# A change to a kernel

A Trainium2 kernel in raw Bass for eight cores. Each change is traced through the code before it is run; then its result is given, and at the end why.

## The inputs

From the reference program:

~~~python
D_MODEL = 2048
BATCH = 1
SEQ = 512
DEPTH = 1
DEC_BATCH = 8
DEC_SEQ = 16
PAST_LEN = 1024
CHUNK = 64
HEAD_DIM = 128
H_FOX = 8
H_BAND = 8
W_FOX = H_FOX * HEAD_DIM
W_BAND = H_BAND * HEAD_DIM
LEFT_CHUNKS = 8
BAND_CHUNKS = LEFT_CHUNKS + 1
BAND_WINDOW = LEFT_CHUNKS * CHUNK
REL_MAX = 128
Q_BLOCK = 128
N_KEYS = 128
N_EXPERTS = N_KEYS * N_KEYS
PEER_HEADS = 8
PEER_TOPK = 16
PEER_QDIM = 256
PEER_HALF = PEER_QDIM // 2
PEER_BLOCK = 128
EPS = 1e-6
FORGET_BIAS = 3.0
ADA_SCALE = 0.5
C_IN = 3 * W_FOX + H_FOX + 3 * W_BAND + 2 * D_MODEL
kernel_name = 'fox_band_peer_adaln_streaming_step'
_drawn_inputs = setup_inputs
def setup_inputs(seed: int = 0) -> dict:
    key = jax.random.key(seed)
    ks = jax.random.split(key, 24)
    nrm = lambda k, shape, s: jax.random.normal(k, shape, jnp.float32) * s
    band_len = min(BAND_WINDOW, PAST_LEN)
    return {
        'x_prompt': nrm(ks[0], (BATCH, SEQ, D_MODEL), 1.0),
        'x_sample': nrm(ks[1], (DEC_BATCH, DEC_SEQ, D_MODEL), 1.0),
        'c_prompt': nrm(ks[2], (BATCH, D_MODEL), 1.0),
        'c_sample': nrm(ks[3], (DEC_BATCH, D_MODEL), 1.0),
        'cache_fox_k': nrm(ks[4], (DEPTH, DEC_BATCH, PAST_LEN, H_FOX, HEAD_DIM), 1.0),
        'cache_fox_v': nrm(ks[5], (DEPTH, DEC_BATCH, PAST_LEN, H_FOX, HEAD_DIM), 1.0),
        'cache_fox_logf': jax.nn.log_sigmoid(FORGET_BIAS + nrm(ks[6], (DEPTH, DEC_BATCH, PAST_LEN, H_FOX), 1.0)),
        'cache_band_k': nrm(ks[7], (DEPTH, DEC_BATCH, band_len, H_BAND, HEAD_DIM), 1.0),
        'cache_band_v': nrm(ks[8], (DEPTH, DEC_BATCH, band_len, H_BAND, HEAD_DIM), 1.0),
        'w_ada': nrm(ks[9], (DEPTH, D_MODEL, 6 * D_MODEL), ADA_SCALE * D_MODEL ** -0.5),
        'b_ada': nrm(ks[10], (DEPTH, 6 * D_MODEL), 0.01),
        'norm_mix': 1.0 + nrm(ks[11], (DEPTH, D_MODEL), 0.01),
        'norm_ffn': 1.0 + nrm(ks[12], (DEPTH, D_MODEL), 0.01),
        'w_in': nrm(ks[13], (DEPTH, D_MODEL, C_IN), D_MODEL ** -0.5),
        'b_forget': FORGET_BIAS + nrm(ks[14], (DEPTH, H_FOX), 0.5),
        'rel_bias': nrm(ks[15], (DEPTH, H_BAND, 2 * REL_MAX + 1), 0.5),
        'w_branch_fox': nrm(ks[16], (DEPTH, W_FOX, D_MODEL), W_FOX ** -0.5),
        'w_branch_band': nrm(ks[17], (DEPTH, W_BAND, D_MODEL), W_BAND ** -0.5),
        'w_out': nrm(ks[18], (DEPTH, D_MODEL, D_MODEL), D_MODEL ** -0.5),
        'w_query': nrm(ks[19], (DEPTH, D_MODEL, PEER_HEADS * PEER_QDIM), D_MODEL ** -0.5),
        'sub_keys': nrm(ks[20], (DEPTH, PEER_HEADS, 2, N_KEYS, PEER_HALF), PEER_HALF ** -0.5),
        'expert_u': nrm(ks[21], (DEPTH, N_EXPERTS, D_MODEL), D_MODEL ** -0.5),
        'expert_v': nrm(ks[22], (DEPTH, N_EXPERTS, D_MODEL), 1.0),
        'norm_final': 1.0 + nrm(ks[23], (D_MODEL,), 0.01),
    }
def setup_inputs(seed=0):
    import zlib
    import numpy as np
    out = dict(_drawn_inputs(seed))
    spreads = {}
    factors = {'cache_fox_logf': 13.344,
     'cache_band_k': 2.686,
     'norm_mix': 5.972,
     'norm_ffn': 11.108,
     'rel_bias': 2.801,
     'norm_final': 33.128}
    for name, (base, spread) in spreads.items():
        noise = np.random.default_rng([zlib.crc32(name.encode()), seed]).standard_normal(out[name].shape)
        drawn = base * np.exp(spread * noise) if base else spread * noise
        out[name] = __import__('jax').numpy.asarray(drawn.astype(out[name].dtype))
    for name, factor in factors.items():
        out[name] = (out[name] * factor).astype(out[name].dtype)
    return out
~~~

## The kernel

This version passes the check below. Parts that the changes do not touch are left out, as marked.

~~~python
from contextlib import ExitStack
import numpy as np
import concourse.bass as bass
from concourse import mybir
F32 = mybir.dt.float32
F32R = mybir.dt.float32r
U32 = mybir.dt.uint32
ALU = mybir.AluOpType
ACT = mybir.ActivationFunctionType
AX = mybir.AxisListType
P = 128
CORES = 8
D = 2048
DC = D // P
TP = 512
NB, TS = 8, 16
CH = TP // CORES
OWN = TS + CH
T = TS + TP
HALF = T // 2
H, HD = 8, 128
PAIRS = H // 2
PW = 2 * TS
PAST, BW = 1024, 512
REL = 128
QUAD = 32
WIDE = 512
NBLK = D // WIDE
QK_SCALE = HD ** -0.5
EPS = 1e-6
NEG = -1e30
LOWEST = -3e38
NKEY, TOPK = 128, 16
NEXP = NKEY * NKEY
ADA_BLOCKS = 6 * NBLK
ADA_FIRST = 2 * NBLK
ADA_LATE = ADA_BLOCKS - 2
ADA_ORDER = [half * NBLK + j for j in range(NBLK) for half in (1, 0)] + list(range(ADA_FIRST, ADA_BLOCKS))
CHUNKS = DC // NBLK
PARTS = 4
QUERIES = 4
TILE = 1024
KPT = TILE // WIDE
HEAD = 2 * P
HEAD_TILES = DC * HEAD // TILE
RAW, SPLIT = 8, 3
AHEAD = 3
RING = 6
GROUPS = 4
PER_GROUP = OWN // GROUPS
class Chip:
    def __init__(self, nc, ctx):
        self.nc, self.ctx = nc, ctx
        self.psum = ctx.enter_context(nc.psum_tensor("psum", [P, 8 * WIDE], F32))
        self.out_ready = self.sem("out_ready")
        self.out_read = self.sem("out_read")
        self.filled = 0
        self.emptied = 0
        self.products = 0
        self.full_at = []
    def sb(self, name, shape, dt=F32, ctx=None):
        return (ctx or self.ctx).enter_context(self.nc.sbuf_tensor(name, shape, dt))
    def sem(self, name):
        return self.nc.alloc_semaphore(name=name)
    def bank(self, b, n=1):
        return self.psum[:, b * WIDE:(b + n) * WIDE]
    def slot(self, u):
        return self.bank(2 * (u % 2)), self.bank(2 * (u % 2) + 1)
    def take_slot(self, pe):
        u = self.filled
        self.filled += 1
        if u >= 2:
            pe.wait_ge(self.out_read, u - 1)
        return self.slot(u)
    def count_fill(self):
        self.products += 1
        self.full_at.append((self.out_ready, self.products))
    def full_slot(self, dve):
        u = self.emptied
        self.emptied += 1
        dve.wait_ge(*self.full_at[u])
        return self.slot(u)
class WeightStream:
# ... lines 84 to 104 left out
    def open_splits(self, ctx):
        self.hi, self.lo = ([self.c.sb(f"weight_{half}{s}", [P, TILE], F32R, ctx) for s in range(SPLIT)] for half in ("hi", "lo"))
    def ready_splits(self, wholes, splits, extra, reach):
        until = splits
        while until < min(splits + extra, len(self.split_at)) and self.split_at[until] < wholes + splits + reach:
            until += 1
        return until
    def load(self, sp, until):
        while self.issued < min(until, len(self.plan)):
            n = self.issued
            if n >= RAW:
                before = n - RAW
                kind = self.plan[before][0]
                if kind == "whole":
                    sp.wait_ge(self.whole_used, self.count[before] + 1)
                else:
                    sp.wait_ge(self.divided[kind], self.cut[before] + 1)
            sp.dma_start(self.raw[:, n % RAW], self.plan[n][1]).then_inc(self.loaded[n % RAW], 16)
            self.issued += 1
    def round(self, act, until):
        while self.cut_hi < until:
            j = self.cut_hi
            n = self.split_at[j]
            self.cut_hi += 1
            act.wait_ge(self.loaded[n % RAW], 16 * (n // RAW + 1))
            if j >= SPLIT:
                act.wait_ge(self.split_used, j - SPLIT + 1)
            act.activation(self.hi[j % SPLIT][:], self.raw[:, n % RAW], ACT.Copy).then_inc(self.rounded, 1)
    def subtract(self, eng, who, until):
        while self.cut_lo[who] < until:
            j = self.cut_lo[who]
            n = self.split_at[j]
            self.cut_lo[who] += 1
            if self.plan[n][0] != who:
                continue
            eng.wait_ge(self.rounded, j + 1)
            eng.tensor_tensor(self.lo[j % SPLIT][:], self.raw[:, n % RAW], self.hi[j % SPLIT][:].bitcast(F32),
                              ALU.subtract).then_inc(self.divided[who], 1)
    def next_split(self, pe):
        j = self.used_split
        n = self.split_at[j]
        self.used_split += 1
        pe.wait_ge(self.divided[self.plan[n][0]], self.cut[n] + 1)
        return self.hi[j % SPLIT], self.lo[j % SPLIT]
    def next_whole(self, pe):
        n = self.whole_at[self.used_whole]
        self.used_whole += 1
        pe.wait_ge(self.loaded[n % RAW], 16 * (n // RAW + 1))
        return self.raw[:, n % RAW]
def load_consts(c, inp, names):
    k = {n: c.sb(f"const_{n}", list(inp[n].shape)) for n in names}
    at = 0
    for name, width in FIRST:
        k[name] = k["first"][:, at:at + width]
        at += width
    return k
class Ada:
    def __init__(self, c, ws, k):
        self.c, self.ws, self.k = c, ws, k
        self.cond_act = k["cond"]
        self.rows = [c.sb(f"ada_rows{b}", [P, WIDE]) for b in range(2)]
        self.features = c.sb("ada_features", [P, ADA_FIRST * 4, 2])
        self.staged = c.sb("ada_staged", [OWN, WIDE])
        self.dram = c.nc.dram_tensor("ada_tokens", [ADA_BLOCKS - ADA_FIRST, OWN, WIDE], F32, kind="Internal").ap()
        self.rows_ready, self.cond_ready = c.sem("ada_rows_ready"), c.sem("cond_ready")
        self.stored = c.sem("ada_stored")
    def multiply_tile(self, pe, n, i):
        bank = self.c.bank(4 + n % 2)
        if i == 0 and n >= 2:
            pe.wait_ge(self.rows_ready, n - 1)
        if i == 2 and n >= ADA_FIRST:
            m = n - ADA_FIRST
            pick = self.k["ident"][0:ADA_BLOCKS - ADA_FIRST, m:m + 1].broadcast_to([ADA_BLOCKS - ADA_FIRST, QUAD])
            pe.matmul(bank[0:QUAD, :], pick, self.k["b_late"][:], start=False, stop=False, skip_group_check=True)
        w = self.ws.next_whole(pe)
        for kk in range(KPT):
            chunk = i * KPT + kk
            q = (chunk + (n >= ADA_FIRST and chunk >= 4)) % 4
            mm = pe.matmul(bank[q * QUAD:(q + 1) * QUAD, :], self.cond_act[:, chunk, :], w[:, kk * WIDE:(kk + 1) * WIDE],
                           start=(chunk < 4), stop=(chunk >= DC - 4), skip_group_check=True)
        mm.then_inc(self.ws.whole_used, 1)
    def multiply(self, pe, n):
        for i in range(WIDE_TILES):
            self.multiply_tile(pe, n, i)
    def copy(self, dve, n):
        dve.wait_ge(self.ws.whole_used, self.last_tile[n] + 1)
        if n >= 2:
            dve.wait_ge(*self.c.full_at[self.turned_slot[n - 2]])
        dve.tensor_copy(self.rows[n % 2][:], self.c.bank(4 + n % 2)).then_inc(self.rows_ready, 1)
    def turn(self, pe, n):
        c = self.c
        a, _ = c.take_slot(pe)
        pe.wait_ge(self.rows_ready, n + 1)
        if n < ADA_FIRST:
            for f in range(4):
                mm = pe.matmul(a[:, f * 2:(f + 1) * 2], self.rows[n % 2][:, f * P:(f + 1) * P],
                               self.k["add_features"][:], start=True, stop=True)
        else:
            mm = pe.matmul(a[0:OWN, :], self.k["add_tokens"][:], self.rows[n % 2][:], start=True, stop=True)
        mm.then_inc(c.out_ready, 1)
        c.count_fill()
    def keep(self, dve, n):
        c = self.c
        self.turned_slot[n] = c.emptied
        a, _ = c.full_slot(dve)
        if n < ADA_FIRST:
            at = slice(4 * ADA_ORDER[n], 4 * ADA_ORDER[n] + 4)
            op = dve.tensor_tensor(self.features[:, at, :], a[:, 0:8].rearrange("p (f c) -> p f c", c=2),
                                   self.k["b_first"][:, at].unsqueeze(2).broadcast_to([P, 4, 2]), ALU.add)
        else:
            m = n - ADA_FIRST
            if n >= ADA_LATE:
                dve.tensor_copy(self.late[:, m * WIDE:(m + 1) * WIDE], a[0:OWN, :]).then_inc(c.out_read, 1)
                return
            if m:
                dve.wait_ge(self.stored, 16 * m)
            op = dve.tensor_copy(self.staged[:], a[0:OWN, :])
        op.then_inc(c.out_read, 1)
    def store(self, act, n, read):
        m = n - ADA_FIRST
        act.wait_ge(self.c.out_read, read)
        act.dma_start(self.dram[m], self.staged[:]).then_inc(self.stored, 16)
def wide_tile(ws, pe, out, x_hi, x_lo, i, tiles):
    w_hi, w_lo = ws.next_split(pe)
    for kk in range(KPT):
        chunk, at = i * KPT + kk, slice(kk * WIDE, (kk + 1) * WIDE)
        pe.matmul(out, x_hi(chunk), w_hi[:, at], start=(chunk == 0), stop=False, skip_group_check=True)
        pe.matmul(out, x_hi(chunk), w_lo[:, at], start=False, stop=False, skip_group_check=True)
        mm = pe.matmul(out, x_lo(chunk), w_hi[:, at], start=False, stop=(chunk == tiles * KPT - 1), skip_group_check=True)
    mm.then_inc(ws.split_used, 1)
def whole_product(ws, pe, out, x, tiles, second_half=None):
    for i in range(tiles):
        if second_half and i == tiles // 2:
            pe.wait_ge(*second_half)
        w = ws.next_whole(pe)
        for kk in range(KPT):
            chunk = i * KPT + kk
            mm = pe.matmul(out, x(chunk), w[:, kk * WIDE:(kk + 1) * WIDE], start=(chunk == 0),
                           stop=(chunk == tiles * KPT - 1), skip_group_check=True)
        mm.then_inc(ws.whole_used, 1)
    return ws.whole_used, ws.used_whole
def narrow_product(ws, pe, out, x_hi, x_lo):
    kt = TILE // P
    for i in range(DC // kt):
        w_hi, w_lo = ws.next_split(pe)
        for kk in range(kt):
            chunk, at = i * kt + kk, slice(kk * P, (kk + 1) * P)
            for j, (w, x) in enumerate(((w_hi, x_hi), (w_hi, x_lo), (w_lo, x_hi))):
                for h in range(2):
                    mm = pe.matmul(out[h][:, 0:HALF], w[:, at], x[:, chunk, h * HALF:(h + 1) * HALF],
                                   start=(chunk == 0 and j == 0), stop=(chunk == DC - 1 and j == 2))
        mm.then_inc(ws.split_used, 1)
    ws.c.full_at.append((ws.split_used, ws.used_split))
# ... lines 258 to 274 left out
WIDE_TILES = DC // KPT
# ... lines 276 to 290 left out
    ada = [(n, i) for n in range(ADA_FIRST, ADA_LATE) for i in range(WIDE_TILES)]
    wide = [(b, i) for b in range(QUERIES + 2 * NBLK) for i in range(WIDE_TILES)]
    turns, stores = [], []
    def some_ada(count):
        steps.extend(stores)
        stores.clear()
        for n in turns:
            steps.append(("ada_turn", n))
            stores.append(("ada_store", n))
        turns.clear()
        for n, i in ada[:count]:
            steps.append(("ada", n, i))
            if i == WIDE_TILES - 1:
                turns.append(n)
        del ada[:count]
    def some_wide(count):
        for b, i in wide[:count]:
            steps.append(("wide", b, i))
            if i == WIDE_TILES - 1:
                stores.append(("query_turn", b) if b < QUERIES else ("gate_store", b - QUERIES))
        del wide[:count]
# ... lines 312 to 319 left out
    for step in (("forget",), ("forget_turn",), ("forget_sum",), ("scores", 0), ("turn_v", 0), ("turn", 0), ("values", 0), ("pad", 0)):
        steps.append(step)
        if step[0] in ("forget", "forget_turn", "scores", "turn_v"):
# ... lines 323 to 344 left out
    for step in (("scores", last), ("turn_v", last), ("turn", last), ("s_scores", 1), ("values", last), ("s_vrows", 1),
                 ("s_turn", 1), ("s_values", 1), ("s_back", 1)):
# ... lines 347 to 351 left out
def tiles_of_step(step):
    return {"kv": 2, "ada": 1, "wide": 1, "part": 1}.get(
        step[0], (8, 4)[step[1]] if step[0] in ("s_scores", "s_values") else 0)
def earlier_splits(plan):
    moved, passed = [], []
    for tile in plan:
        at = len(moved)
        if tile[0] != "whole":
            while at and len(moved) - at < AHEAD and moved[at - 1][0] == "whole" and passed[at - 1] < SPLIT - 1:
                at -= 1
                passed[at] += 1
        moved.insert(at, tile)
        passed.insert(at, 0)
    return moved
# ... lines 366 to 369 left out
    for step in steps:
        n = tiles_of_step(step)
        if step[0] in ("ada", "s_scores", "s_values"):
# ... lines 373 to 380 left out
def mix_stage(c, inp, ws, ada, k, y_t, gate_rows, proj, logf_out):
# ... lines 382 to 384 left out
    with ExitStack() as tmp:
        sb = lambda name, shape, dt=F32: c.sb(name, shape, dt, tmp)
# ... lines 387 to 401 left out
        bias = cum[:, 2:4, :]
# ... lines 403 to 406 left out
        staged = sb("gate_staged", [OWN, WIDE])
# ... lines 408 to 433 left out
        bias_in = [c.sem(f"band_bias_in{b}") for b in range(2)]
        kv_stored = [c.sem(f"kv_stored{b}") for b in range(2)]
        L = [n + TS for n in past]
        emptied, u = {}, c.emptied + 1
        for step in steps:
# ... lines 439 to 445 left out
        with nc.Block() as block:
            @block.sync
            def _(sp):
                sp.dma_start(k["cond"][:], inp["cond"]).then_inc(cond_in, 16)
                for q in range(4):
                    sp.dma_start(x[:, 4 * q:4 * q + 4, :], inp["x_features"][:, 4 * q:4 * q + 4, :]).then_inc(x_in[q], 16)
                ws.load(sp, ws.mix_from + RAW)
            @block.gpsimd
            def _(pool):
                for step in steps:
                    if step[0] == "norm":
                        for i in range(step[1] * CHUNKS, (step[1] + 1) * CHUNKS, 2):
                            pool.wait_ge(hi, i + 1)
                            pool.tensor_tensor(xm_lo[:, i, :], value[:, i % 4, :], xm_hi[:, i, :].bitcast(F32),
                                               ALU.subtract).then_inc(lo_pool, 1)
                    elif step == ("part", NBLK - 1, PARTS - 1):
                        pool.wait_ge(lo_dve, DC // 2)
                        pool.wait_ge(lo_pool, DC // 2)
                        pool.wait_ge(forget_parts, NBLK)
                        pool.memset(q_pad, 0.0).then_inc(zeroed, 1)
                    ws.subtract(pool, "pool", limits[step][0])
            @block.tensor
            def _(pe):
# ... lines 469 to 472 left out
                for i in range(DC):
                    pe.wait_ge(squared["dve" if i % 2 else "act"], i // 2 + 1)
                    for h in range(2):
                        mm = pe.matmul(sums[h][:, 0:HALF], k["ones"][:], value[:, i % 4, h * HALF:(h + 1) * HALF],
# ... lines 477 to 480 left out
                for step in steps:
                    name = step[0]
                    if name == "part":
                        j, u = step[1], step[2]
                        if step[1:] == (NBLK - 1, 0):
                            pe.wait_ge(later_in, 16 * len(LATER))
                        if u == 0:
                            pe.wait_ge(lo_pool, (j + 1) * CHUNKS // 2)
# ... lines 489 to 595 left out
                    elif name == "s_scores":
# ... lines 597 to 600 left out
                        pe.wait_ge(exped, place[step])
                        pe.wait_ge(c.out_read, kv_slot[PAIRS - 1] if r == 0 else kv_slot[2 * PAIRS - 1])
                        q_flat = q_pad.rearrange("p h n -> p (h n)")
                        def stationary(h):
                            return q_flat[:, h * P + h // 2 * PW:h * P + (h // 2 + 1) * PW]
# ... lines 606 to 639 left out
                    elif name == "s_turn":
# ... lines 641 to 648 left out
                        a, _ = c.take_slot(pe)
                        pe.transpose(a[0:TS, 0:P], s_prob[:, past[r]:L[r]], k["ident"][:]).then_inc(c.out_ready, 1)
                        c.count_fill()
                        probs["s", r] = c.filled
# ... lines 653 to 676 left out
            def _(act):
# ... lines 678 to 693 left out
                for step in steps:
# ... lines 695 to 697 left out
                    if name == "norm":
                        act.wait_ge(mult_ready, step[1] + 1)
                        for i in range(step[1] * CHUNKS, (step[1] + 1) * CHUNKS):
# ... lines 701 to 706 left out
                            act.activation(value[:, i % 4, 0:TS], x[:, i, 0:TS], ACT.Identity, scale=mult[:, i, 1:2],
                                           bias=ada.features[:, i, 1:2]).then_inc(affine, 1)
                        ws.round(act, limits[step][0])
                    elif name == "forget_sum":
                        act.wait_ge(c.out_read, emptied[step])
                        for b in range(2):
                            act.dma_start(bias[:, b, :], inp["band_bias"][b]).then_inc(bias_in[b], 16)
                    elif name == "forget":
                        act.wait_ge(f_step, 4)
                        act.activation(ex, ex, ACT.Exp).then_inc(f_act, 1)
                        act.wait_ge(f_act, 1)
                        act.activation(lg, ex, ACT.Ln, bias=1.0).then_inc(f_act, 1)
                    elif name == "forget_turn":
                        act.wait_ge(f_step, 6)
# ... lines 721 to 725 left out
                    elif name == "scores":
                        i = place[step]
                        act.wait_ge(maxed, i + 1)
                        act.activation(prob[:], prob[:], ACT.Exp, scale=-1.0, bias=stat[:, 0:1], accum_out=stat[:, 1:2]).then_inc(exped, 1)
                        if step[1] == PAIRS - 1:
                            act.wait_ge(exped, i + 1)
                            act.dma_start(k["mask"][:], inp["band_mask"]).then_inc(mask_in, 16)
                        elif PAIRS <= step[1] < 2 * PAIRS - 2:
                            b = step[1] % 2
                            act.dma_start(bias[:, b, :], inp["band_bias"][step[1] - PAIRS + 2]).then_inc(bias_in[b], 16)
                        elif step[1] == 2 * PAIRS - 1:
                            act.dma_start(s_bias[:, 0:L[1]], inp["sample_bias"]).then_inc(s_bias_in, 16)
                    elif name == "gate_store":
                        act.wait_ge(wide_read, QUERIES + step[1] + 1)
                        act.dma_start(gate_rows[step[1]], staged[:]).then_inc(gate_stored, 16)
                    elif name == "ada_store":
                        ada.store(act, step[1], emptied["ada_turn", step[1]])
                    elif name == "s_scores":
                        i, r = place[step], step[1]
                        act.wait_ge(maxed, i + 1)
                        act.activation(s_prob[:, 0:L[r]], c.bank(4, 3)[:, 0:L[r]], ACT.Exp, bias=stat[:, 0:1],
                                       accum_out=stat[:, 1:2]).then_inc(exped, 1)
                for b in range(2):
                    act.wait_ge(kv_stored[b], 16 * PAIRS)
                act.wait_ge(gate_stored, 16 * 2 * NBLK)
                act.wait_ge(ada.stored, 16 * (ADA_LATE - ADA_FIRST))
                act.wait_ge(logf_stored, 16)
            @block.vector
            def _(dve):
                def read(op):
                    op.then_inc(c.out_read, 1)
                def softmax(i, scores, p_out, add=None):
                    dve.wait_ge(scored, i + 1)
                    if i:
                        dve.wait_ge(probed, i)
                    if add is None:
                        dve.tensor_reduce(stat[:, 0:1], scores, AX.X, ALU.max, negate=True).then_inc(maxed, 1)
                    else:
                        dve.tensor_tensor_reduce(out=p_out, in0=scores, in1=add, scale=-1.0, scalar=-LOWEST, op0=ALU.add,
                                                 op1=ALU.min, accum_out=stat[:, 0:1]).then_inc(maxed, 1)
                    dve.wait_ge(exped, i + 1)
                    dve.reciprocal(stat[:, 2:3], stat[:, 1:2]).then_inc(recip, 1)
                    dve.wait_ge(recip, i + 1)
                    dve.tensor_scalar(p_out, p_out, stat[:, 2:3], None, ALU.mult).then_inc(probed, 1)
                for i in range(1, DC, 2):
                    if i % 4 == 1:
# ... lines 772 to 786 left out
                for step in steps:
# ... lines 788 to 827 left out
                    elif name == "forget":
                        dve.wait_ge(later_in, 16 * len(LATER))
                        a, b = c.full_slot(dve)
                        dve.tensor_scalar(z[:, 0:HALF], a[0:H, 0:HALF], k["b_forget"][:], None, ALU.add)
                        dve.tensor_scalar(z[:, HALF:T], b[0:H, 0:HALF], k["b_forget"][:], None, ALU.add).then_inc(f_step, 1)
                        dve.wait_ge(f_step, 1)
                        dve.sem_inc(c.out_read, 1)
                        dve.tensor_scalar(mn, z[:], 0.0, None, ALU.min).then_inc(f_step, 1)
                        dve.tensor_scalar(ex, z[:], 0.0, None, ALU.max).then_inc(f_step, 1)
                        dve.wait_ge(f_step, 3)
                        dve.tensor_tensor(ex, mn, ex, ALU.subtract).then_inc(f_step, 1)
# ... lines 839 to 852 left out
                    elif name == "wide" and step[2] == WIDE_TILES - 1:
                        n, rows = step[1], c.bank(7)[0:OWN, :]
                        dve.wait_ge(ws.split_used, wide_full[n])
                        if n < QUERIES:
                            dve.tensor_scalar(q_rows[:, n % 2, :], rows, QK_SCALE, None, ALU.mult).then_inc(wide_read, 1)
                            continue
                        g = n - QUERIES
                        if g:
                            dve.wait_ge(gate_stored, 16 * g)
                        dve.tensor_copy(staged[:], rows).then_inc(wide_read, 1)
                    elif name == "query_turn":
                        n = step[1]
# ... lines 865 to 882 left out
                    elif name == "scores":
                        p = step[1]
                        add = k["mask"][:]
                        if p >= PAIRS:
                            add = bias[:, p % 2, :]
                            dve.wait_ge(bias_in[p % 2], 16 * ((p - PAIRS) // 2 + 1))
                            dve.wait_ge(mask_in, 16)
                            dve.tensor_tensor(add, add, k["mask"][:], ALU.add).then_inc(masked, 1)
                            dve.wait_ge(masked, p - PAIRS + 1)
                        elif p == 0:
                            dve.wait_ge(later_in, 16 * len(LATER))
                        softmax(place[step], c.bank(6), prob[:], add)
                    elif name == "turn_v":
# ... lines 896 to 937 left out
def final_stage(c, inp, ws, ada, k, y_t, gate_rows, x_own, idx_t, gate_t, x_norm, ada_rows, y_out):
    nc = c.nc
    with ExitStack() as tmp:
        sb = lambda name, shape, dt=F32: c.sb(name, shape, dt, tmp)
        rows = sb("expert_rows", [P, RING, D])
        x_hi, x_lo = (sb(f"token_{n}", [P, D], F32R) for n in ("hi", "lo"))
        pick = [sb(f"pick_token{b}", [P, P], F32R) for b in range(4)]
# ... lines 945 to 971 left out
        (cleared, x_split, picked, spread, dotted, zeroed, gelu, gated, widened, summed, copied, joined, added, done, square_done, root, stored) = (
            c.sem(f"expert_{n}") for n in ("cleared", "x_split", "picked", "spread", "dotted", "zeroed", "gelu", "gated", "widened", "summed",
                                            "copied", "joined", "added", "done", "square", "root", "stored"))
        small_in, keys_in, ada_in = c.sem("third_in"), c.sem("sub_keys_in"), c.sem("ada_in")
        gates_in = [c.sem(f"gates_in{r}") for r in range(2)]
        sem = {n: c.sem(f"third_{n}") for n in ("gated", "scaled", "x2", "squares", "root", "xn", "raised", "modulated", "shifted", "step", "exp", "found")}
# ... lines 978 to 981 left out
        def query_slot(eng, m, which):
            u = first_query + 2 * m + which
            eng.wait_ge(*c.full_at[u])
            return c.slot(u)[0]
        ada.late = ada_rows
        with nc.Block() as block:
            @block.sync
            def _(sp):
                branch, out = ws.mix_from + 2 * NBLK * H // KPT, ws.mix_from + 2 * NBLK * H // KPT + NBLK * WIDE_TILES
                for r in range(2):
                    sp.dma_start(sig[:, r, :].rearrange("t (n c) -> t n c", c=WIDE),
                                 gate_rows[r * NBLK:(r + 1) * NBLK].rearrange("n t c -> t n c")).then_inc(gates_in[r], 16)
                ws.load(sp, branch)
                early = ADA_LATE - ADA_FIRST
                for first, last in ((0, NBLK), (NBLK, early)):
                    sp.dma_start(ada_rows[:, first * WIDE:last * WIDE].rearrange("t (n c) -> t n c", c=WIDE),
                                 ada.dram[first:last].rearrange("n t c -> t n c")).then_inc(ada_in, 16)
                    if first == 0:
                        sp.dma_start(x_own[:], inp["x_own"]).then_inc(small_in, 16)
                        ws.load(sp, branch + RAW)
                sp.dma_start(gain, inp["norm_ffn"].broadcast_to([OWN, D])).then_inc(small_in, 16)
                ws.load(sp, out)
                sp.dma_start(keys, inp["sub_keys"]).then_inc(keys_in, 16)
                ws.load(sp, end)
                sp.wait_ge(ws.whole_used, len(ws.whole_at))
                sp.dma_start(last_gain, inp["norm_final"].broadcast_to([OWN, D])).then_inc(gain_in, 16)
                for i, half in enumerate((slice(0, D // 2), slice(D // 2, D))):
                    sp.wait_ge(done, 4 + i)
                    sp.dma_start(y_out[:, half], x_norm[:, half]).then_inc(stored, 16)
                sp.wait_ge(stored, 32)
            @block.tensor
            def _(pe):
                def turn_half(src, half):
                    slot = c.take_slot(pe)
                    for i in range(8):
                        mm = pe.transpose(slot[i // 4][:, (i % 4) * OWN:(i % 4 + 1) * OWN],
                                          src[:, (half * 8 + i) * P:(half * 8 + i + 1) * P], k["ident"][0:OWN, 0:OWN])
                    mm.then_inc(c.out_ready, 1)
                    c.count_fill()
                    return c.filled
                for g in range(NBLK):
                    fox_full.append(whole_product(ws, pe, c.bank(NBLK + g)[0:OWN, :], lambda i: y_t[:, 0, i, :], H // KPT))
# ... lines 1024 to 1043 left out
                def query_turn(m):
                    a, _ = c.take_slot(pe)
                    pe.wait_ge(query_in, m + 1)
                    for i in range(2):
                        mm = pe.transpose(a[:, i * OWN:(i + 1) * OWN], q_rows[:, m % 2, i * P:(i + 1) * P], k["ident"][0:OWN, 0:OWN])
                    mm.then_inc(c.out_ready, 1)
                    c.count_fill()
                def query_scores(m):
                    turned = c.filled
                    a, _ = c.take_slot(pe)
                    pe.wait_ge(c.out_read, turned)
                    for i in range(2):
                        mm = pe.matmul(a[0:OWN, i * P:(i + 1) * P], q_t[:, m % 2, i, :], keys[:, 2 * m + i, :], start=True, stop=True)
                    mm.then_inc(c.out_ready, 1)
                    c.count_fill()
# ... lines 1059 to 1080 left out
                a, _ = c.take_slot(pe)
                pe.transpose(a[:, 0:OWN], found[:, 0, :], k["ident"][0:OWN, 0:OWN]).then_inc(c.out_ready, 1)
                c.count_fill()
                pe.wait_ge(sem["found"], 2)
                a, _ = c.take_slot(pe)
                pe.transpose(a[:, 0:OWN], found[:, 2, :], k["ident"][0:OWN, 0:OWN]).then_inc(c.out_ready, 1)
                c.count_fill()
                for n in range(ADA_LATE, ADA_BLOCKS):
                    ada.turn(pe, n)
                pe.wait_ge(c.out_read, c.filled)
                pe.wait_ge(ada.rows_ready, ADA_BLOCKS)
                pe.wait_ge(x_split, 2)
                for t in range(OWN):
# ... lines 1094 to 1113 left out
                for n in range(NBLK):
                    pe.wait_ge(copied, n + 1)
                    pe.matmul(c.bank(4 + n)[0:OWN, :], k["ungroup"][:], sums[:, n * WIDE:(n + 1) * WIDE], start=True,
                              stop=True).then_inc(joined, 1)
            @block.scalar
            def _(act):
                for r in range(2):
                    act.wait_ge(gates_in[r], 16)
                    act.activation(sig[:, r, :], sig[:, r, :], ACT.Sigmoid).then_inc(sem["gated"], 1)
                act.activation(col[:, 3 + NBLK:4 + NBLK], k["ones"][0:OWN, 0:1], ACT.Sqrt)
                for n in range(NBLK):
                    act.wait_ge(sem["x2"], n + 1)
                    act.activation(sig[:, 1, n * WIDE:(n + 1) * WIDE], x_own[:, n * WIDE:(n + 1) * WIDE], ACT.Square,
                                   accum_out=col[:, 3 + n:4 + n]).then_inc(sem["squares"], 1)
                act.wait_ge(sem["xn"], 1)
                act.activation(col[:, 1:2], col[:, 1:2], ACT.Sqrt).then_inc(sem["root"], 1)
                act.wait_ge(cleared, 2)
                act.wait_ge(sem["modulated"], NBLK)
                act.activation(x_hi[0:OWN, :], x_norm[:], ACT.Copy).then_inc(x_split, 1)
                def exp_best(n):
                    act.wait_ge(sem["shifted"], n + 1)
                    act.activation(best[:, 2 * n:2 * n + 2], best[:, 2 * n:2 * n + 2], ACT.Exp).then_inc(sem["exp"], 1)
                for m in range(H):
                    act.wait_ge(*query_full[m])
                    act.activation(q_rows[:, m % 2, :], c.bank(6 + m % 2)[0:OWN, 0:HEAD], ACT.Copy).then_inc(query_in, 1)
                    a = query_slot(act, m, 0)
                    act.activation(q_t[:, m % 2], a[:, 0:2 * OWN].rearrange("p (i t) -> p i t", t=OWN),
                                   ACT.Copy).then_inc(c.out_read, 1)
                    a = query_slot(act, m, 1)
                    act.activation(score[:, 2 * m:2 * m + 2, :], a[0:OWN, 0:HEAD].rearrange("t (m k) -> t m k", k=NKEY),
                                   ACT.Copy).then_inc(c.out_read, 1)
                    if m % 2 == 0 and m:
                        exp_best(m // 2 - 1)
                exp_best(NBLK - 1)
                for t in range(OWN):
                    if t >= 4:
                        act.wait_ge(spread, t - 3)
                    act.activation(pick[t % 4][:], k["ones"][:], ACT.Copy, scale=k["ident"][:, t:t + 1]).then_inc(picked, 1)
                act.wait_ge(dotted, OWN)
                act.activation(weight[:], hidden[:], ACT.Gelu).then_inc(gelu, 1)
                act.activation(last_col[:, 3 + NBLK:4 + NBLK], k["ones"][0:OWN, 0:1], ACT.Sqrt)
                for n in range(NBLK):
                    act.wait_ge(added, n + 1)
                    at = slice(n * WIDE, (n + 1) * WIDE)
                    act.activation(last_square[:, at], x_own[:, at], ACT.Square, accum_out=last_col[:, 3 + n:4 + n]).then_inc(square_done, 1)
                act.wait_ge(done, 2)
                act.activation(last_col[:, 1:2], last_col[:, 1:2], ACT.Sqrt).then_inc(root, 1)
            @block.vector
            def _(dve):
                def read(op):
                    op.then_inc(c.out_read, 1)
                def keep_turned(half):
                    slot = c.full_slot(dve)
                    for j in range(2):
                        at = slice(half * 8 + j * 4, half * 8 + j * 4 + 4)
                        op = dve.tensor_copy(mixed[:, at, :], slot[j][:, 0:4 * OWN].rearrange("p (i t) -> p i t", t=OWN))
                    read(op)
# ... lines 1171 to 1217 left out
                def after(op):
                    op.then_inc(sem["step"], 1)
                    stepped[0] += 1
                    dve.wait_ge(sem["step"], stepped[0])
# ... lines 1222 to 1257 left out
                        op = dve.tensor_tensor(onehot[s], k["iota"][0:OWN, :].unsqueeze(1).unsqueeze(1).broadcast_to(grid),
                                               rank[:, s, hs].unsqueeze(3).broadcast_to(grid), ALU.is_equal)
# ... lines 1260 to 1305 left out
                for n, at in enumerate(blocks):
                    dve.tensor_copy(sums[:, at], c.bank(n)).then_inc(copied, 1)
                for n, at in enumerate(blocks):
                    dve.wait_ge(joined, n + 1)
# ... lines 1310 to 1325 left out
            def _(pool):
                for buf in (x_hi, x_lo):
                    pool.memset(buf[:].bitcast(F32), 0.0).then_inc(cleared, 1)
                pool.memset(wide_w[:], 0.0).then_inc(zeroed, 1)
                pool.wait_ge(c.out_read, c.indexed)
                for i in range(2 * OWN):
                    if i >= RING:
                        before = i - RING
                        if before < OWN:
                            pool.wait_ge(dotted, before + 1)
                        else:
                            pool.wait_ge(summed, before - OWN + 1)
                    table = inp["expert_u"] if i < OWN else inp["expert_v"]
                    t = i % OWN
                    pool.indirect_dma_start(out=rows[:, i % RING, :], out_offset=None, in_=table,
                                            in_offset=bass.IndirectOffsetOnAxis(ap=idx_t[:, t:t + 1], axis=0)).then_inc(
                                                gathered[i % RING], 16)
FIRST = (("ones", P), ("add_features", 2), ("b_first", 2 * DC), ("norm_mix", DC))
LATER = ("ident", "add_heads", "add_tokens", "b_late", "b_forget", "mask", "pick_heads", "head_rows", "new_mask", "iota", "ungroup")
CONSTS = ("cond", "first") + LATER
def build(nc, inp, proj, logf, y_out):
    with ExitStack() as ctx:
        c = Chip(nc, ctx)
        plan, counts, last_tile, whole = [], {}, {}, 0
        source = {"kv": ("w_kv", "pool"),
                  "part": ("w_kv_first", "pool"), "ada": ("w_ada", "whole"), "wide": ("w_wide", "dve")}
        for step in mix_schedule():
            n = tiles_of_step(step)
            if not n:
                continue
            if step[0] in ("s_scores", "s_values"):
                tiles = inp[("fox", "band")[step[1]] + ("_k" if step[0] == "s_scores" else "_v")]
                plan += [("whole", tiles[i]) for i in range(n)]
                whole += n
                continue
            array, kind = source[step[0]]
            if step[0] == "ada":
                plan.append((kind, inp[array][ADA_ORDER[step[1]] * WIDE_TILES + step[2]]))
                whole += 1
                last_tile[step[1]] = whole - 1
                continue
            at = counts.get(step[0], 0)
            plan += [(kind, inp[array][at + i]) for i in range(n)]
            counts[step[0]] = at + n
        plan = earlier_splits(plan)
        mix_from = len(plan)
        for array in ("w_branch", "w_out", "w_peer_query"):
            plan += [("whole", inp[array][i]) for i in range(inp[array].shape[0])]
            whole += inp[array].shape[0]
        for n in range(ADA_LATE, ADA_BLOCKS):
            plan += [("whole", inp["w_ada"][n * WIDE_TILES + i]) for i in range(WIDE_TILES)]
            whole += WIDE_TILES
            last_tile[n] = whole - 1
        k = load_consts(c, inp, CONSTS)
        ws = WeightStream(c, plan)
        ws.mix_from = mix_from
        ada = Ada(c, ws, k)
        ada.last_tile, ada.turned_slot = last_tile, {}
        gate_rows = nc.dram_tensor("gate_rows", [2 * NBLK, OWN, WIDE], F32, kind="Internal").ap()
        y_t = c.sb("mixer_out", [P, 2, H, OWN])
        mix_stage(c, inp, ws, ada, k, y_t, gate_rows, proj, logf)
        x_own, x_norm = c.sb("x_own", [OWN, D]), c.sb("x_norm", [OWN, D])
        ada_rows = c.sb("ada_rows", [OWN, (ADA_BLOCKS - ADA_FIRST) * WIDE])
        idx_t, gate_t = c.sb("expert_index", [P, OWN], U32), c.sb("expert_gate", [P, OWN])
        final_stage(c, inp, ws, ada, k, y_t, gate_rows, x_own, idx_t, gate_t, x_norm, ada_rows, y_out)
def wide_tiles(w):
    d, n = w.shape
    return np.ascontiguousarray(w.reshape(d // P // KPT, KPT, P, n // WIDE, WIDE).transpose(3, 0, 2, 1, 4)).reshape(-1, P, TILE)
def head_tiles(w):
    d, n = w.shape
    kt = TILE // HEAD
    return np.ascontiguousarray(w.reshape(d // P // kt, kt, P, n // HEAD, HEAD).transpose(3, 0, 2, 1, 4)).reshape(-1, P, TILE)
def narrow_tiles(w):
    d, n = w.shape
    kt = TILE // P
    return np.ascontiguousarray(w.reshape(d // P // kt, kt, P, n // P, P).transpose(3, 0, 2, 1, 4)).reshape(-1, P, TILE)
def shared_layout(a):
# ... lines 1403 to 1414 left out
    pick_heads = np.zeros((H, PAIRS, P), np.float32)
    for h in range(H):
        pick_heads[h, h // 2, (h % 2) * CH:(h % 2 + 1) * CH] = 1
    add_features = np.zeros((P, 2), np.float32)
    add_tokens = np.zeros((P, OWN), np.float32)
    for q in range(P // QUAD):
        add_features[q * QUAD, 0] = add_features[q * QUAD + 1, 1] = 1
        add_tokens[q * QUAD, TS:] = 1
        add_tokens[q * QUAD + 1, :TS] = 1
    head_rows = np.repeat(np.eye(H, dtype=np.float32), TS, axis=1)
    i = np.arange(TS)
    new_mask = np.tile(np.where(i[None, :] <= i[:, None], 0, NEG).astype(np.float32), (H, 1))
    ungroup = np.zeros((P, OWN), np.float32)
    for t in range(OWN):
        ungroup[(t % GROUPS) * QUAD + t // GROUPS, t] = 1
    d = BW + i[:, None] - np.arange(BW + TS)[None, :]
    b_ada = a["b_ada"][0]
    return {
        "w_ada": wide_tiles(a["w_ada"][0]),
        "first": np.concatenate([np.ones((P, P), np.float32), add_features, feature_major(b_ada[:2 * D]),
                                 feature_major(a["norm_mix"][0])], axis=1),
        "b_late": np.ascontiguousarray(b_ada[2 * D:].reshape(-1, WIDE)),
        "norm_ffn": a["norm_ffn"][0][None], "norm_final": a["norm_final"][None],
        "w_forget": np.ascontiguousarray(np.pad(w_in[:, f0:f1], ((0, 0), (0, QUAD - H))).reshape(DC, P, QUAD).transpose(1, 0, 2)),
        "w_wide": np.concatenate([wide_tiles(np.concatenate([part["fq"], part["bq"]], axis=1)), wide_tiles(w_in[:, g0:])]),
        "w_kv": narrow_tiles(np.concatenate(pairs[4:], axis=1)),
        "w_kv_first": np.ascontiguousarray(np.concatenate(pairs[:4], axis=1).reshape(NBLK, CHUNKS, P, PARTS, 2, P).transpose(
            0, 3, 2, 4, 1, 5)).reshape(-1, P, TILE),
        "w_branch": np.concatenate([wide_tiles(a[n][0]) for n in ("w_branch_fox", "w_branch_band")]),
        "w_out": wide_tiles(a["w_out"][0]), "w_peer_query": head_tiles(a["w_query"][0]),
        "b_forget": np.ascontiguousarray(a["b_forget"][0][:, None]),
        "sub_keys": np.ascontiguousarray(a["sub_keys"][0].reshape(2 * H, NKEY, P).transpose(2, 0, 1)),
        "expert_u": a["expert_u"][0], "expert_v": a["expert_v"][0],
        "sample_bias": np.ascontiguousarray(a["rel_bias"][0][:, np.clip(d, -REL, REL) + REL].reshape(H * TS, BW + TS)),
        "ident": eye, "add_heads": np.pad(np.tile(np.eye(H, dtype=np.float32), (P // QUAD, 1, 1)), ((0, 0), (0, QUAD - H), (0, 0))).reshape(P, H), "add_tokens": add_tokens,
        "pick_heads": pick_heads, "head_rows": head_rows, "new_mask": new_mask,
        "iota": np.tile(np.arange(TOPK, dtype=np.float32), (P, 1)), "ungroup": ungroup,
    }
# ... lines 1453 to 1478 left out
def kernel(**inputs):
# ... lines 1480 to 1485 left out
    inp = {n[3:]: nc.dram_tensor(n, v.shape, mybir.dt.from_np(v.dtype), kind="ExternalInput").ap()
           for n, v in maps[0].items()}
    proj = nc.dram_tensor("out_kv", [2 * PAIRS, 4, P, OWN], F32, kind="ExternalOutput").ap()
    logf = nc.dram_tensor("out_logf", [H, OWN], F32, kind="ExternalOutput").ap()
    y_out = nc.dram_tensor("out_y", [OWN, D], F32, kind="ExternalOutput").ap()
# ... lines 1491 to 1502 left out
~~~

## The check

Each version is built for the chip and then run in the instruction-level simulator with its race detector on. The run must end, and the outputs must be finite and agree with the reference within bounds. A version can fail by a data race, a semaphore race, a deadlock, NaN or inf, wrong values, a read of memory that it has not written, or a refusal by the build. The simulator fills memory that was never written with NaN and refuses most reads of bytes that still belong to an earlier tile.

## Change 1, to the kernel above

~~~diff
--- before.py
+++ after.py
@@ -164,22 +164,18 @@
         self.cond_act = k["cond"]
         self.rows = [c.sb(f"ada_rows{b}", [P, WIDE]) for b in range(2)]
         self.features = c.sb("ada_features", [P, ADA_FIRST * 4, 2])
-        self.staged = c.sb("ada_staged", [OWN, WIDE])
+        self.staged = [c.sb(f"ada_staged{b}", [OWN, WIDE]) for b in range(2)]
         self.dram = c.nc.dram_tensor("ada_tokens", [ADA_BLOCKS - ADA_FIRST, OWN, WIDE], F32, kind="Internal").ap()
         self.rows_ready, self.cond_ready = c.sem("ada_rows_ready"), c.sem("cond_ready")
-        self.stored = c.sem("ada_stored")
+        self.stored, self.bias_in = c.sem("ada_stored"), c.sem("ada_bias_in")
     def multiply_tile(self, pe, n, i):
         bank = self.c.bank(4 + n % 2)
         if i == 0 and n >= 2:
             pe.wait_ge(self.rows_ready, n - 1)
-        if i == 2 and n >= ADA_FIRST:
-            m = n - ADA_FIRST
-            pick = self.k["ident"][0:ADA_BLOCKS - ADA_FIRST, m:m + 1].broadcast_to([ADA_BLOCKS - ADA_FIRST, QUAD])
-            pe.matmul(bank[0:QUAD, :], pick, self.k["b_late"][:], start=False, stop=False, skip_group_check=True)
         w = self.ws.next_whole(pe)
         for kk in range(KPT):
             chunk = i * KPT + kk
-            q = (chunk + (n >= ADA_FIRST and chunk >= 4)) % 4
+            q = chunk % 4
             mm = pe.matmul(bank[q * QUAD:(q + 1) * QUAD, :], self.cond_act[:, chunk, :], w[:, kk * WIDE:(kk + 1) * WIDE],
                            start=(chunk < 4), stop=(chunk >= DC - 4), skip_group_check=True)
         mm.then_inc(self.ws.whole_used, 1)
@@ -213,17 +209,19 @@
                                    self.k["b_first"][:, at].unsqueeze(2).broadcast_to([P, 4, 2]), ALU.add)
         else:
             m = n - ADA_FIRST
-            if n >= ADA_LATE:
-                dve.tensor_copy(self.late[:, m * WIDE:(m + 1) * WIDE], a[0:OWN, :]).then_inc(c.out_read, 1)
-                return
-            if m:
-                dve.wait_ge(self.stored, 16 * m)
-            op = dve.tensor_copy(self.staged[:], a[0:OWN, :])
+            rows = self.late[:, m * WIDE:(m + 1) * WIDE] if n >= ADA_LATE else self.staged[m % 2][:]
+            dve.wait_ge(self.bias_in, 16 * (m + 1) if n < ADA_LATE else 16 * (ADA_LATE - ADA_FIRST + 1))
+            op = dve.tensor_tensor(rows, a[0:OWN, :], rows, ALU.add)
         op.then_inc(c.out_read, 1)
+    def load_bias(self, act, n, bias):
+        m = n - ADA_FIRST
+        if m >= 2:
+            act.wait_ge(self.stored, 16 * (m - 1))
+        act.dma_start(self.staged[m % 2][:], bias[:, m * WIDE:(m + 1) * WIDE].broadcast_to([OWN, WIDE])).then_inc(self.bias_in, 16)
     def store(self, act, n, read):
         m = n - ADA_FIRST
         act.wait_ge(self.c.out_read, read)
-        act.dma_start(self.dram[m], self.staged[:]).then_inc(self.stored, 16)
+        act.dma_start(self.dram[m], self.staged[m % 2][:]).then_inc(self.stored, 16)
 def wide_tile(ws, pe, out, x_hi, x_lo, i, tiles):
     w_hi, w_lo = ws.next_split(pe)
     for kk in range(KPT):
@@ -738,6 +736,8 @@
                     elif name == "gate_store":
                         act.wait_ge(wide_read, QUERIES + step[1] + 1)
                         act.dma_start(gate_rows[step[1]], staged[:]).then_inc(gate_stored, 16)
+                    elif name == "ada" and step[1] >= ADA_FIRST and step[2] == 0:
+                        ada.load_bias(act, step[1], inp["b_late"])
                     elif name == "ada_store":
                         ada.store(act, step[1], emptied["ada_turn", step[1]])
                     elif name == "s_scores":
@@ -1000,6 +1000,8 @@
                         sp.dma_start(x_own[:], inp["x_own"]).then_inc(small_in, 16)
                         ws.load(sp, branch + RAW)
                 sp.dma_start(gain, inp["norm_ffn"].broadcast_to([OWN, D])).then_inc(small_in, 16)
+                sp.dma_start(ada_rows[:, early * WIDE:], inp["b_late"][:, early * WIDE:].broadcast_to(
+                    [OWN, (ADA_BLOCKS - ADA_LATE) * WIDE])).then_inc(ada.bias_in, 16)
                 ws.load(sp, out)
                 sp.dma_start(keys, inp["sub_keys"]).then_inc(keys_in, 16)
                 ws.load(sp, end)
@@ -1341,7 +1343,7 @@
                                             in_offset=bass.IndirectOffsetOnAxis(ap=idx_t[:, t:t + 1], axis=0)).then_inc(
                                                 gathered[i % RING], 16)
 FIRST = (("ones", P), ("add_features", 2), ("b_first", 2 * DC), ("norm_mix", DC))
-LATER = ("ident", "add_heads", "add_tokens", "b_late", "b_forget", "mask", "pick_heads", "head_rows", "new_mask", "iota", "ungroup")
+LATER = ("ident", "add_heads", "add_tokens", "b_forget", "mask", "pick_heads", "head_rows", "new_mask", "iota", "ungroup")
 CONSTS = ("cond", "first") + LATER
 def build(nc, inp, proj, logf, y_out):
     with ExitStack() as ctx:
@@ -1433,7 +1435,7 @@
         "w_ada": wide_tiles(a["w_ada"][0]),
         "first": np.concatenate([np.ones((P, P), np.float32), add_features, feature_major(b_ada[:2 * D]),
                                  feature_major(a["norm_mix"][0])], axis=1),
-        "b_late": np.ascontiguousarray(b_ada[2 * D:].reshape(-1, WIDE)),
+        "b_late": np.ascontiguousarray(b_ada[2 * D:][None]),
         "norm_ffn": a["norm_ffn"][0][None], "norm_final": a["norm_final"][None],
         "w_forget": np.ascontiguousarray(np.pad(w_in[:, f0:f1], ((0, 0), (0, QUAD - H))).reshape(DC, P, QUAD).transpose(1, 0, 2)),
         "w_wide": np.concatenate([wide_tiles(np.concatenate([part["fq"], part["bq"]], axis=1)), wide_tiles(w_in[:, g0:])]),
~~~

### Trace

1. The hunks in order.
- `Ada.__init__`: `self.staged` becomes two [80, 512] fp32 buffers, and a single semaphore `ada_bias_in` is added.
- `multiply_tile`: the bias matmul at `i == 2` into quadrant 0 of bank 4 or 5 is removed, and `q` becomes `chunk % 4`.
- `keep`: a `tensor_tensor` add over PSUM rows and the bias already in `rows`. The wait on `stored` goes, and a wait on `bias_in` comes.
- `load_bias`: new ACT DMA from DRAM `b_late` into `staged[m % 2]`, with a wait on `stored` from m = 2.
- `store`: reads `staged[m % 2]`.
- Mixer ACT: calls `load_bias` at `("ada", n, 0)` for n >= 8.
- Final SP: a DMA fills the last two blocks of `ada_rows`, incrementing `bias_in`.
- `LATER` loses `b_late`; its host layout becomes [1, 8192].

2. Constants. D = 2048 and WIDE = 512 give NBLK = 4, ADA_BLOCKS = 24, ADA_FIRST = 8, ADA_LATE = 22. So m runs 0..13 in the mixer and 14, 15 late. `b_ada[2 * D:]` has 8192 entries, that is 16 blocks of 512. Slice m is [1, 512], broadcast to [80, 512]; the last slice ends at 8192. The late DMA has shape [80, 1024] on both sides. The shapes fit.

3. Is the accumulation still right without the bias matmul? Chunk 0..3 each use `start=True` in quadrants 0..3, chunks 4..11 accumulate, and 12..15 stop. With `q = chunk % 4` each quadrant gets four chunks. The old shift only permuted later chunks over the quadrants. `add_tokens` sums all four quadrants, so the sum is the same apart from rounding, and the bias now enters after it. The cleared bits are per bank and quadrant, as the Trainium skill's PSUM page states, so the four starts do not hurt each other. Closed by `start=(chunk < 4)`.

4. Is the new DVE operation legal? `dve.tensor_tensor(rows, a[0:OWN, :], rows, ALU.add)` takes one PSUM input and one SBUF input, all from partition 0, all fp32. Output and second input are the same elements at the same positions. One PSUM tensor input is allowed.

5. Space. Two staged buffers cost 2048 B per partition more; the [16, 512] constant `b_late` gives back 2048 B. The net is nil.

6. Are the removed reads of `k["b_late"]` and the count of `later_in` consistent? The only printed use was in the removed matmul. The waits use `16 * len(LATER)`; the loading code is left out, but the name list is the one source for `load_consts`. No stale name is visible.

7. Buffer reuse of `staged[m % 2]`. For m = 2, `act.wait_ge(self.stored, 16 * (m - 1))` is 16, so store 0 is complete; for m = 7 it is 96, stores 0..5; for m = 13 it is 192, stores 0..11. Is the store of m - 2 ahead of this load on ACT? In `some_ada`, the call flushes earlier stores, emits the turn of a finished block, and then emits tiles. With one block per call, block m's call flushes store m - 2 first, then emits turn m - 1, then `(n, 0)`. The actual counts are in the left-out part of `mix_schedule`. In that shape exactly m - 1 stores have been issued, so the wait cannot borrow from a later one. Also `store` waits for `out_read` of its turn, which follows the DVE add. In that shape, bytes of the same buffer are ordered.

8. Now the new wait in `keep`: `dve.wait_ge(self.bias_in, 16 * (m + 1) if n < ADA_LATE else ...)`. Which increments can be outstanding when it runs? All mixer bias loads increment the one `bias_in`. At m = 0, `load_bias` issues a DMA with no wait. At m = 1, `if m >= 2` is false, so a second DMA goes out with no wait either. DVE then needs `bias_in >= 16` to mean that load 0 has landed in `staged[0]`.

9. Does anything order load 1 after load 0, or after DVE's wait for 16? The schedule puts `("ada_turn", 8)` at the start of a call, followed directly by the tiles of block 9 when the call boundary lies between blocks. If the boundary lies inside a call, `("ada", 9, 0)` comes even before the turn. ACT does nothing printed at `ada_turn`; its `ada_store` for block 8 is appended to `stores` and emitted only in a later `some_ada`. So ACT reaches load 1 without having waited for `out_read` of block 8's keep. ACT never waits on `bias_in`.

10. Could another ACT wait give the order indirectly? Besides the `out_read` wait of `ada_store`, between the loads ACT waits for `out_read` in other steps, `f_step`, `f_act`, `exped`, `maxed`, `wide_read`, `mask_in` and rounding semaphores, depending on the step. None up to load 1 depends on the DVE instruction of `keep(8)`, because that step is adjacent to or after `("ada", 9, 0)`, and DVE runs it in step order. Up to there DVE has not consumed load 0 at all. Lines 695 to 697 are left out; the rounding visible in `ws.round` waits on loads and `split_used` from PE, not on the bias. PE's turn of block 8 is also not gated by bias 0.

11. Middle trip: m = 7. Its load waits `stored >= 96`, which proves loads 0..5 were consumed. Load 6 may still be in flight when load 7 is issued. DVE's `keep` for m = 6 waits for 112; 96 is settled, and the remaining 16 may be made from load 6 and load 7 increments together. Last: m = 13 waits 192 and leaves load 12 open. The pattern recurs for m from 0 to 7 and from 9 to 12.

12. Does the same ACT queue settle it? The Trainium skill's DMA page says completion is not FIFO per issuing engine, and that two DMAs in flight on one semaphore let an intermediate threshold pass before the earlier one has landed; it asks for one semaphore per slot in flight. The 80 partitions spread over 16 engines each finishing on its own, so partial counts can mix. The surrounding code keeps separate semaphores for such cases: `bias_in[b]`, `gates_in[r]`, `x_in[q]`, `loaded[n % RAW]`. Here two buffers share one counter. This is a wait that different increments can meet, and behind it a possible read of `staged[0]` while load 0 writes.

13. The late wait: 16 * 15 = 240 is the total of 14 mixer loads and the one late DMA, so it is exact. The late columns `early * WIDE:` do not touch the columns loaded from `ada.dram`. SP issues it after `gain`, before `ws.load(sp, out)`, with no wait on its result, so it makes no cycle.

14. Deadlock: `load_bias` blocks ACT only on stores already issued on ACT in the schedule of step 7; DVE's wait depends on ACT loads issued at `(n, 0)`, before the turn n. No cycle shows in printed lines.

15. Weighing. Arithmetic, shapes and space hold, and buffer reuse in the shape assumed in step 7. The fault met first is the intermediate wait on `ada_bias_in` with loads m and m + 1 both possibly in flight; it follows from program order on ACT, not from a particular timing. The associated data race is the consequence of the same gap. The forecast is a semaphore race reported at the first bias loads of the mixer.

Verdict before the run: it fails with a semaphore race (chance of passing: 10 in 100).

### Result

The version failed with a semaphore race.

~~~text
SemaphoreRace: DVE (I-7046) waits for semaphore $118 ada_bias_in >= 16, which can be met by Activation (I-6186) (incremented it to 16) and also by Activation (I-6219) (incremented it to 32): on hardware the wait may pass after either.
~~~

## Trying a fix

Steps 8 to 12 found this: DVE I-7046 is the first `keep`, waiting for `ada_bias_in >= 16`; Activation I-6186 and I-6219 are loads 0 and 1, both issued without a wait, into different buffers. Each buffer needs its own counter. The stores' shared counter gets the same split.

~~~diff
--- before.py
+++ after.py
@@ -168,5 +168,6 @@
         self.dram = c.nc.dram_tensor("ada_tokens", [ADA_BLOCKS - ADA_FIRST, OWN, WIDE], F32, kind="Internal").ap()
         self.rows_ready, self.cond_ready = c.sem("ada_rows_ready"), c.sem("cond_ready")
-        self.stored, self.bias_in = c.sem("ada_stored"), c.sem("ada_bias_in")
+        self.stored = [c.sem(f"ada_stored{b}") for b in range(2)]
+        self.bias_in = [c.sem(f"ada_bias_in{b}") for b in range(2)]
     def multiply_tile(self, pe, n, i):
         bank = self.c.bank(4 + n % 2)
@@ -211,5 +212,8 @@
             m = n - ADA_FIRST
             rows = self.late[:, m * WIDE:(m + 1) * WIDE] if n >= ADA_LATE else self.staged[m % 2][:]
-            dve.wait_ge(self.bias_in, 16 * (m + 1) if n < ADA_LATE else 16 * (ADA_LATE - ADA_FIRST + 1))
+            if n < ADA_LATE:
+                dve.wait_ge(self.bias_in[m % 2], 16 * (m // 2 + 1))
+            else:
+                dve.wait_ge(self.bias_in[0], 16 * ((ADA_LATE - ADA_FIRST) // 2 + 1))
             op = dve.tensor_tensor(rows, a[0:OWN, :], rows, ALU.add)
         op.then_inc(c.out_read, 1)
@@ -217,10 +221,10 @@
         m = n - ADA_FIRST
         if m >= 2:
-            act.wait_ge(self.stored, 16 * (m - 1))
-        act.dma_start(self.staged[m % 2][:], bias[:, m * WIDE:(m + 1) * WIDE].broadcast_to([OWN, WIDE])).then_inc(self.bias_in, 16)
+            act.wait_ge(self.stored[m % 2], 16 * (m // 2))
+        act.dma_start(self.staged[m % 2][:], bias[:, m * WIDE:(m + 1) * WIDE].broadcast_to([OWN, WIDE])).then_inc(self.bias_in[m % 2], 16)
     def store(self, act, n, read):
         m = n - ADA_FIRST
         act.wait_ge(self.c.out_read, read)
-        act.dma_start(self.dram[m], self.staged[m % 2][:]).then_inc(self.stored, 16)
+        act.dma_start(self.dram[m], self.staged[m % 2][:]).then_inc(self.stored[m % 2], 16)
 def wide_tile(ws, pe, out, x_hi, x_lo, i, tiles):
     w_hi, w_lo = ws.next_split(pe)
@@ -749,5 +753,6 @@
                     act.wait_ge(kv_stored[b], 16 * PAIRS)
                 act.wait_ge(gate_stored, 16 * 2 * NBLK)
-                act.wait_ge(ada.stored, 16 * (ADA_LATE - ADA_FIRST))
+                for b in range(2):
+                    act.wait_ge(ada.stored[b], 16 * (ADA_LATE - ADA_FIRST) // 2)
                 act.wait_ge(logf_stored, 16)
             @block.vector
@@ -1002,5 +1007,5 @@
                 sp.dma_start(gain, inp["norm_ffn"].broadcast_to([OWN, D])).then_inc(small_in, 16)
                 sp.dma_start(ada_rows[:, early * WIDE:], inp["b_late"][:, early * WIDE:].broadcast_to(
-                    [OWN, (ADA_BLOCKS - ADA_LATE) * WIDE])).then_inc(ada.bias_in, 16)
+                    [OWN, (ADA_BLOCKS - ADA_LATE) * WIDE])).then_inc(ada.bias_in[0], 16)
                 ws.load(sp, out)
                 sp.dma_start(keys, inp["sub_keys"]).then_inc(keys_in, 16)
~~~

On one buffer, load m waits for store m - 2, which follows the add that waited for load m - 2, so no two increments of one counter overlap. Each counter ends the mixer at 112; the late load brings `bias_in[0]` to 128. Two more semaphores are allocated and no SBUF. The remaining risks are a left-out use of `ada.stored` and a left-out schedule that puts a load before the store it waits for, which would deadlock. Chance of passing: 83 in 100.

The patched version passed the check.

The run confirms that per-buffer load counters close the reported wait; the patched version was not run on a chip. The patch cures the fault and gives up nothing of the change, only two more semaphores. It also splits `ada.stored`, which no run tested alone, so the need for that is not proven. The cause calls the wait "the first `keep`"; `keep` also serves blocks below ADA_FIRST, and the wait belongs to n = 8, m = 0. The forecast's deadlock risk rested on left-out lines.

## Why change 1 failed

The deciding rule is in the Trainium skill's DMA page: completion is not FIFO per issuing engine, and with two DMAs in flight on one semaphore an intermediate count does not prove that the earlier DMA landed. A chip could therefore pass the wait early and add stale bytes of `staged[0]`. No such chip run is shown (not run). Before the change the bias was the constant `b_late`, loaded with the `LATER` set, whose waits ask for the total, `16 * len(LATER)`.

The trace in hindsight. The forecast was right. Steps 8 to 12 decided it.

One detail of step 10 is false: it lists `mask_in` among ACT's waits, but in the printed lines ACT only increments it, with `.then_inc(mask_in, 16)`, and DVE waits for it. The conclusion of the step does not rest on it. The numbers hold when recounted: m = 7 waits for 96, stores 0..5; m = 13 waits for 192, stores 0..11; the late total is 16 * 15 = 240.

Steps 7 and 14 rest on left-out `mix_schedule` lines for the sizes of the `some_ada` calls, and step 10 partly on the left-out ACT lines. The message settles step 10's doubt for the first pair only. The patched version keeps the place of each load in the schedule and passed, so no deadlock arises from that order.

To carry over. When a change double-buffers a DMA-filled tile, check that each buffer has its own completion semaphore, or that the next DMA on a shared one is ordered after the consumer's wait for the previous one, or after the completion increments that this wait counts. Count the DMAs that can be in flight at each intermediate threshold, starting with the first trips that skip the reuse wait.
